# A change to a kernel

A Trainium2 kernel in raw Bass. Each change is traced through the code before it is run; then its result is given, and at the end why.

## The inputs

From the reference program:

~~~python
D_MODEL = 1024
BATCH = 1
SEQ = 512
DEPTH = 2
N_MIXERS = 3
D_FF = 2816
LN_EPS = 1e-5
ALPHA = (2 * DEPTH) ** 0.25
BETA = (8 * DEPTH) ** -0.25
GRID_W = 64
NA_HEADS = 16
NA_HEAD_DIM = D_MODEL // NA_HEADS
NA_ROWS = 8
NA_COLS = 16
NA_QB = 16
HGRN_HEAD_DIM = 128
HGRN_HEADS = D_MODEL // HGRN_HEAD_DIM
HGRN_CHUNK = 64
S5_GROUP_CH = 16
S5_STATE = 64
S5_GROUPS = D_MODEL // S5_GROUP_CH
S5_GROUP_BLOCK = 16
N_NA_LAYERS = (DEPTH + N_MIXERS - 1) // N_MIXERS
N_HGRN_LAYERS = (DEPTH + N_MIXERS - 2) // N_MIXERS
N_S5_LAYERS = (DEPTH + N_MIXERS - 3) // N_MIXERS
kernel_name = 'hybrid_na_hgrn2_s5_macaron_deepnorm_encoder'
_drawn_inputs = setup_inputs
def setup_inputs(seed: int = 0) -> dict:
    key = jax.random.key(seed)
    ks = jax.random.split(key, 24)
    d = D_MODEL
    def nrm(k, shape, s):
        return jax.random.normal(k, shape, jnp.float32) * s
    s5_shape = (N_S5_LAYERS, 2, S5_GROUPS, S5_STATE)
    n_idx = jnp.arange(S5_STATE, dtype=jnp.float32)
    return {
        'x': nrm(ks[0], (BATCH, SEQ, d), 1.0),
        'c': nrm(ks[1], (BATCH, d), 1.0),
        'ada_w': nrm(ks[2], (DEPTH, d, 9 * d), d ** -0.5),
        'ada_b': nrm(ks[3], (DEPTH, 9 * d), 0.01),
        'ln_g': 1.0 + nrm(ks[4], (DEPTH, 3, d), 0.01),
        'ln_b': nrm(ks[5], (DEPTH, 3, d), 0.01),
        'ffn_w_in': nrm(ks[6], (DEPTH, 2, d, 2 * D_FF), d ** -0.5),
        'ffn_w_out': nrm(ks[7], (DEPTH, 2, D_FF, d), BETA * D_FF ** -0.5),
        'na_w_qkv': nrm(ks[8], (N_NA_LAYERS, d, 3 * d), d ** -0.5),
        'na_rpb': nrm(ks[9], (N_NA_LAYERS, NA_HEADS, 2 * NA_ROWS - 1, 2 * NA_COLS - 1), 0.1),
        'na_w_out': nrm(ks[10], (N_NA_LAYERS, d, d), BETA * d ** -0.5),
        'hgrn_w_in': nrm(ks[11], (N_HGRN_LAYERS, d, 5 * d), d ** -0.5),
        'hgrn_lb_logits': nrm(ks[12], (2, DEPTH, d), 0.1),
        'hgrn_norm_g': 1.0 + nrm(ks[13], (N_HGRN_LAYERS, d), 0.01),
        'hgrn_w_out': nrm(ks[14], (N_HGRN_LAYERS, d, d), BETA * d ** -0.5),
        's5_a_re': -0.5 + nrm(ks[15], s5_shape, 0.01),
        's5_a_im': math.pi * n_idx + nrm(ks[16], s5_shape, 0.01),
        's5_log_dt': jax.random.uniform(ks[17], (N_S5_LAYERS, 2, S5_GROUPS), jnp.float32, math.log(1e-3), math.log(1e-1)),
        's5_b_re': nrm(ks[18], (N_S5_LAYERS, S5_GROUPS, S5_STATE, S5_GROUP_CH), (2 * S5_GROUP_CH) ** -0.5),
        's5_b_im': nrm(ks[19], (N_S5_LAYERS, S5_GROUPS, S5_STATE, S5_GROUP_CH), (2 * S5_GROUP_CH) ** -0.5),
        's5_c_re': nrm(ks[20], (N_S5_LAYERS, S5_GROUPS, S5_GROUP_CH, S5_STATE), S5_STATE ** -0.5),
        's5_c_im': nrm(ks[21], (N_S5_LAYERS, S5_GROUPS, S5_GROUP_CH, S5_STATE), S5_STATE ** -0.5),
        's5_d': nrm(ks[22], (N_S5_LAYERS, d), 1.0),
        's5_w_out': nrm(ks[23], (N_S5_LAYERS, d, 2 * d), BETA * d ** -0.5),
    }
def setup_inputs(seed=0):
    import zlib
    import numpy as np
    out = dict(_drawn_inputs(seed))
    spreads = {}
    factors = {'ada_b': 7.337, 'na_rpb': 8.0, 'hgrn_lb_logits': 8.0, 'hgrn_norm_g': 8.0}
    for name, (base, spread) in spreads.items():
        noise = np.random.default_rng([zlib.crc32(name.encode()), seed]).standard_normal(out[name].shape)
        drawn = base * np.exp(spread * noise) if base else spread * noise
        out[name] = jnp.asarray(drawn.astype(out[name].dtype))
    for name, factor in factors.items():
        out[name] = (out[name] * factor).astype(out[name].dtype)
    return out
~~~

## The kernel

This version passes the check below. Parts that the changes do not touch are left out, as marked.

~~~python
from contextlib import ExitStack
import concourse.bass as bass
from concourse import mybir
class Phase:
    def __init__(self, kind, iters, body, kt, ffn=None, layer=None, sub=None, half=None, tile0=0, mixer=None, last=False,
                 per_tile=1, ln=None):
        self.kind, self.iters, self.body, self.kt = kind, iters, body, kt
        self.ffn, self.layer, self.sub, self.half, self.tile0 = ffn, layer, sub, half, tile0
        self.mixer, self.last, self.per_tile, self.ln = mixer, last, per_tile, ln
        self.ada = None
class AdaRide:
    def __init__(self, slot0, first):
        self.slot0, self.first = slot0, first
P = 128
ALU = mybir.AluOpType
ACT = mybir.ActivationFunctionType
F32 = mybir.dt.float32
F32R = mybir.dt.float32r
BF16 = mybir.dt.bfloat16
U8 = mybir.dt.uint8
NEG = -3.0e38
T = 512
D = 1024
KT = D // P
F = 2816
FT = F // P
LAYERS = 2
MODS = 9
EPS = 1e-5
ALPHA = (2 * LAYERS) ** 0.25
GRID = 64
ROWS = T // GRID
NA_HEADS = 16
HD = D // NA_HEADS
QB = 16
CB = GRID // QB
KW = 32
KEYS = ROWS * KW
KEY_START = [0, 8, 24, 32]
VARIANT = [0, 1, 1, 2]
SHIFT = [16, 8, 0]
RPB_R, RPB_C = 15, 31
TAB_C = 64
HEADS = 8
CH = 64
NCH = T // CH
HALF_PAIRS = [12, 10]
NLN = 6
class Semaphores:
    def __init__(self, sem):
        self.w_hi_done = sem("w_hi_done")
        self.w_lo_done = sem("w_lo_done")
        self.unit_done = sem("unit_done")
        self.pair_free = sem("pair_free")
        self.silu_done = sem("silu_done")
        self.g32_done = sem("g32_done")
        self.g_hi_done = sem("g_hi_done")
        self.g_ready = sem("g_ready")
        self.y_read = sem("y_read")
        self.x_copied = sem("x_copied")
        self.zsum_done = sem("zsum_done")
        self.sq_done = sem("sq_done")
        self.qsum_done = sem("qsum_done")
        self.zeroed = sem("zeroed")
        self.stat_done = sem("stat_done")
        self.mean2_done = sem("mean2_done")
        self.var1_done = sem("var1_done")
        self.var_done = sem("var_done")
        self.sd_done = sem("sd_done")
        self.rstd_done = sem("rstd_done")
        self.cent_done = sem("cent_done")
        self.norm_done = sem("norm_done")
        self.h_hi_done = sem("h_hi_done")
        self.h_ready = sem("h_ready")
        self.x_ready = sem("x_ready")
        self.const_done = sem("const_done")
        self.small_in = sem("small_in")
        self.vec_mm = sem("vec_mm")
        self.vec_done = sem("vec_done")
        self.silu_c = sem("silu_c")
        self.lb_act = sem("lb_act")
        self.cols = sem("cols")
        self.x_loaded = sem("x_loaded")
        self.xt_mm = sem("xt_mm")
# ... lines 85 to 155 left out
def plan_phases():
    phases = []
    def add(**k):
        phases.append(Phase(**k))
    for ffn in range(4):
# ... lines 161 to 174 left out
    unit = pair = otile = stat = 0
    uses, last_user = [0] * 5, [None] * 5
    for n, ph in enumerate(phases):
        ph.n = n
        ph.u0, ph.p0, ph.y0, ph.t0 = unit, pair, otile, stat
        ph.uses, ph.last_user = list(uses), list(last_user)
        for s in range(ph.body):
            uses[s] += ph.iters
            last_user[s] = unit + (ph.iters - 1) * ph.body + s
        unit += ph.iters * ph.body
        if ph.kind == "in":
            pair += 2 * ph.iters
        if ph.kind == "out":
            otile += KT
            if ph.last:
                stat += KT
    phases[-1].units = unit
    return phases
def build(nc, x_in, c_in, ada_w, ada_b, ln_g, ln_b, ffn_w_in, ffn_w_out, na_w_qkv, na_rpb, na_w_out,
          hgrn_w_in, hgrn_lb_logits, hgrn_norm_g, hgrn_w_out, out):
    phases = plan_phases()
    ctx = ExitStack()
    with ctx:
        def sb(name, shape, dt=F32, where=ctx):
            return where.enter_context(nc.sbuf_tensor(name, shape, dt))
        x = sb("x", [P, KT, T])
        h_hi = sb("h_hi", [P, KT, T], F32R)
        h_lo = sb("h_lo", [P, KT, T], F32R)
        raw = [sb(f"raw{s}", [P, KT, P]) for s in range(4)]
        w_hi = [sb(f"w_hi{s}", [P, KT, P], F32R) for s in range(4)]
        w_lo = [sb(f"w_lo{s}", [P, KT, P], F32R) for s in range(4)]
        zt = [sb(f"zt{i}", [P, T]) for i in range(2)]
        sq = sb("sq", [P, T])
        zsum = sb("zsum", [P, T])
        qsum = sb("qsum", [P, T])
        rstd = sb("rstd", [P, T])
        var = sb("var", [P, T])
        mean2 = sb("mean2", [P, T])
        h32 = [sb(f"h32_{i}", [P, T]) for i in range(2)]
        ident = sb("ident", [P, P])
        mean_w = sb("mean_w", [P, P])
        head_w = sb("head_w", [P, P])
        one = sb("one", [P, 1])
        eps_col = sb("eps_col", [P, 1])
        vec = sb("vec", [P, 3, P])
        c_silu = sb("c_silu", [P, KT])
        mods = sb("mods", [P, LAYERS, MODS, KT])
        A = sb("A", [P, NLN, KT])
        B = sb("B", [P, NLN, KT])
        M = sb("M", [P, NLN, KT])
        AG = sb("AG", [P, NLN, KT])
        AB = sb("AB", [P, NLN, KT])
# ... lines 227 to 287 left out
        table = nc.dram_tensor("bias_rows", [NA_HEADS, RPB_R + 1, TAB_C], F32)
        ps = ctx.enter_context(nc.psum_tensor("ps", [P, 8, 512], F32))
        S = Semaphores(lambda name: ctx.enter_context(nc.semaphore(name)))
# ... lines 291 to 298 left out
        def unit_of(ph, i, s):
            return ph.u0 + ph.body * i + s
# ... lines 301 to 313 left out
        def slot_free(eng, sem, ph, i, s):
            if isinstance(i, int) and i == 0:
                if ph.last_user[s] is not None:
                    eng.wait_ge(sem, ph.last_user[s] + 1)
            else:
                eng.wait_ge(sem, unit_of(ph, i, s) - ph.body + 1)
        def lot(ph, i, s):
            return i * 16 + 16 * (ph.uses[s] + 1)
        def drive(eng, convert, finish, end, after, ride=None):
# ... lines 323 to 342 left out
        def ph_h(ph):
            return [0, 2, 3, 5][ph.ffn]
        def g_base(ph):
            return phases[ph.n - 1].p0
        @block.sync
        def _(sp):
            def load(ph, i, s):
                slot_free(sp, S.w_lo_done, ph, i, s)
                if ph.kind == "hg" and s == 4 and isinstance(i, int):
                    sp.wait_ge(S.unit_done, ph.u0)
                sp.dma_start(raw[s][:, 0:ph.kt, :], source(ph, i, s)).then_inc(S.w_loaded[s], 16)
            def ada_loads(ph, i, s, at):
                layer, m = at
                for k in (2 * s, 2 * s + 1):
                    sp.wait_ge(S.ada_step, (i + ph.ada.slot0) * 8 + k - 1)
                    sp.dma_start(ada_raw[k % 2][:], ada[layer, k, :, bass.ds(m * D, D)]).then_inc(S.ada_loaded[k % 2], 16)
            def tab_loads(i):
                for hp in range(2):
                    if not isinstance(i, int):
                        sp.wait_ge(S.bias_done, i * 2 + hp - 1)
                    sp.dma_start(tab[hp][:].rearrange("p a b -> p (a b)"),
                                 bass.AP(tensor=table, offset=i * (2 * (RPB_R + 1) * TAB_C) + hp * (RPB_R + 1) * TAB_C,
                                         ap=[[1, QB], [TAB_C, ROWS], [1, ROWS * TAB_C]])).then_inc(S.tab_loaded[hp], 16)
# ... lines 366 to 411 left out
        def _(act):
            def convert(ph, i, s):
                act.wait_ge(S.w_loaded[s], lot(ph, i, s))
                slot_free(act, S.unit_done, ph, i, s)
                nc.scalar.activation(w_hi[s][:, 0:ph.kt, :], raw[s][:, 0:ph.kt, :], ACT.Copy).then_inc(S.w_hi_done, 1)
            def finish(ph, i, s):
# ... lines 418 to 442 left out
                if ph.kind == "hg":
                    act.wait_ge(S.unit_done, unit_of(ph, i, s) + 1)
                    bank = ps[:, [0, 1, 2, 0, 1][s], :]
                    if s == 0:
                        if not (isinstance(i, int) and i == 0):
                            act.wait_ge(S.ho_ready, i)
                        nc.scalar.activation(q_raw[:], bank, ACT.Copy)
                        nc.scalar.activation(q_sig[:], bank, ACT.Sigmoid).then_inc(S.ev_done, 1)
                    if s == 1:
                        nc.scalar.activation(v_raw[:], bank, ACT.Copy).then_inc(S.ev_done, 1)
                    if s in (2, 3):
                        nc.scalar.activation(f_sig[s - 2][:], bank, ACT.Sigmoid).then_inc(S.ev_done, 1)
                    if s == 4:
                        nc.scalar.activation(gt_raw[:], bank, ACT.Copy)
                        nc.scalar.activation(gt_sig[:], bank, ACT.Sigmoid).then_inc(S.ev_done, 1)
            def wait_heads(i):
                if not (isinstance(i, int) and i == 0):
                    act.wait_ge(S.s_mm, i * 2)
            def end(ph, i):
                if ph.kind == "na":
                    act.wait_ge(S.vkey_mm, i + 1)
                    if not (isinstance(i, int) and i == 0):
                        act.wait_ge(S.pv_mm, i * 2)
                    nc.scalar.activation(v_key[:], ps[:, 5:7, :], ACT.Copy).then_inc(S.vkey_ready, 1)
                    for hp in range(2):
                        head = i * 2 + hp
# ... lines 469 to 473 left out
                    act.wait_ge(S.pt_mm, i * 2 + 2)
                    nc.scalar.activation(p_key[1][:], ps[:, 5:7, :], ACT.Copy).then_inc(S.pt_ready1, 1)
                if ph.kind == "hg":
                    act.wait_ge(S.vtok_mm, i + 1)
                    nc.scalar.activation(v_tok[:], ps[:, 3, :], ACT.Copy).then_inc(S.vtok_ready, 1)
                    for d in range(2):
                        n = i * 2 + d
                        act.wait_ge(S.f_done, n + 1)
                        nc.scalar.activation(lg[d][:], f_sig[d][:], ACT.Ln).then_inc(S.lg_done, 1)
                    for d in range(2):
# ... lines 484 to 488 left out
                        lo = 1 - d
                        nc.scalar.activation(gam[d][:, lo:lo + NCH - 1], gam_t[d][:, lo:lo + NCH - 1], ACT.Exp).then_inc(S.gam_done, 1)
                    for d in range(2):
                        act.wait_ge(S.kkt_mm, i * 2 + d + 1)
                        nc.scalar.activation(kk_tok[d][:], ps[:, 3, :], ACT.Copy).then_inc(S.kkt_ready, 1)
                    act.wait_ge(S.inter_mm, i * 2 + 2)
                    nc.scalar.activation(v_raw[:], ps[:, 7, :], ACT.Square).then_inc(S.osq_done, 1)
                    act.wait_ge(S.ms_mm, i + 1)
                    nc.scalar.activation(q_sig[:], ps[:, 3, :], ACT.Ln, bias=eps_col[:]).then_inc(S.lnv_done, 1)
                    act.wait_ge(S.lnv_done, i + 1)
                    nc.scalar.activation(q_sig[:], q_sig[:], ACT.Exp, scale=-0.5).then_inc(S.hrstd_done, 1)
            def make_h(n):
                for k in range(KT):
                    act.wait_ge(S.norm_done, n * KT + k + 1)
                    if n * KT + k >= 2:
                        act.wait_ge(S.h_ready, n * KT + k - 1)
                    nc.scalar.activation(h32[k % 2][:], x[:, k, :], ACT.Identity, bias=B[:, n, k:k + 1], scale=A[:, n, k:k + 1])
                    nc.scalar.activation(h_hi[:, k, :], x[:, k, :], ACT.Identity, bias=B[:, n, k:k + 1],
                                         scale=A[:, n, k:k + 1]).then_inc(S.h_hi_done, 1)
            def after(ph):
                if ph.kind != "out" or not ph.last:
                    return
                n = ph.ln
                act.wait_ge(S.stat_done, 2 * n + 1)
                nc.scalar.activation(mean2[:], ps[:, 6, :], ACT.Square).then_inc(S.mean2_done, 1)
                act.wait_ge(S.var_done, n + 1)
                nc.scalar.activation(var[:], var[:], ACT.Sqrt).then_inc(S.sd_done, 1)
                if n < NLN - 1:
                    make_h(n + 1)
                else:
                    for k in range(KT):
                        act.wait_ge(S.norm_done, (n + 1) * KT + k + 1)
                        nc.scalar.activation(x[:, k, :], x[:, k, :], ACT.Identity, bias=AB[:, n, k:k + 1],
                                             scale=AG[:, n, k:k + 1]).then_inc(S.fin_done, 1)
                    for t in range(T // P):
                        act.wait_ge(S.fin_mm, 2 * t + 1)
                        nc.scalar.activation(x_tok[:, t, 0:D // 2], ps[:, 2 * t, :], ACT.Copy).then_inc(S.fin_left, 1)
            act.wait_ge(S.vec_done, 1)
            nc.scalar.activation(c_silu[:], ps[:, 6, 2 * P + 40:2 * P + 48], ACT.Silu).then_inc(S.silu_c, 1)
            for k in range(KT):
                act.wait_ge(S.xt_mm, k + 1)
                nc.scalar.activation(x[:, k, :], ps[:, k % 6, :], ACT.Copy, scale=ALPHA).then_inc(S.xt_done, 1)
            act.wait_ge(S.lb_act, 1)
            nc.scalar.activation(small[:, 0], small[:, 0], ACT.Exp)
# ... lines 533 to 538 left out
        def _(dve):
            count = {"cols": 0}
            def col(ins):
                count["cols"] += 1
                ins.then_inc(S.cols, 1)
                dve.wait_ge(S.cols, count["cols"])
            def convert(ph, i, s):
                dve.wait_ge(S.w_hi_done, unit_of(ph, i, s) + 1)
                nc.vector.tensor_tensor(w_lo[s][:, 0:ph.kt, :], raw[s][:, 0:ph.kt, :], w_hi[s][:, 0:ph.kt, :].bitcast(F32),
                                        ALU.subtract).then_inc(S.w_lo_done, 1)
            def finish(ph, i, s):
                if ph.kind == "in" and s % 2 == 1:
# ... lines 551 to 557 left out
                    nc.vector.tensor_tensor(g_lo[:, bass.ds(i * 2 + par, 1)], g32[par][:],
                                            g_hi[:, bass.ds(i * 2 + par, 1)].bitcast(F32), ALU.subtract).then_inc(S.g_ready, 1)
                if ph.kind == "out" and s % ph.per_tile == ph.per_tile - 1:
                    j = s // ph.per_tile
# ... lines 562 to 565 left out
                    if not ph.last:
                        if ph.ln > 0:
                            dve.wait_ge(S.x_ready, KT * ph.ln)
                        nc.vector.scalar_tensor_tensor(out=xo, in0=ps[:, 4 + j % 2, :], scalar=m[:, bass.ds(tile, 1)], in1=xo,
                                                       op0=ALU.mult, op1=ALU.add).then_inc(S.y_read, 1)
                    else:
                        if ph.ffn is None:
                            dve.wait_ge(S.x_ready, KT * ph.ln)
                        else:
                            dve.wait_ge(S.y_read, ph.y0 + 2)
                        dve.wait_ge(S.qsum_done, tile + ph.t0 + 1)
                        nc.vector.scalar_tensor_tensor(out=zt[j % 2][:], in0=ps[:, 4 + j % 2, :], scalar=m[:, bass.ds(tile, 1)],
                                                       in1=xo, op0=ALU.mult, op1=ALU.add).then_inc(S.y_read, 1)
                        dve.wait_ge(S.y_read, tile + ph.y0 + 3)
                        nc.vector.tensor_scalar(xo, zt[j % 2][:], 1.0, None, ALU.mult).then_inc(S.x_copied, 1)
# ... lines 581 to 697 left out
            def ada_steps(slot, k, w, arrived):
# ... lines 699 to 703 left out
                else:
                    dve.wait_ge(S.ada_step, slot * 8 + k)
                    nc.vector.scalar_tensor_tensor(out=acc[:], in0=w, scalar=c_silu[:, k:k + 1], in1=acc[:],
                                                   op0=ALU.mult, op1=ALU.add).then_inc(S.ada_step, 1)
                if k == KT - 1:
                    dve.wait_ge(S.ada_step, slot * 8 + 8)
# ... lines 710 to 712 left out
            def ride_ada(ph, i, s):
                for k in (2 * s, 2 * s + 1):
                    slot = i + ph.ada.slot0
                    uses = (slot - 2) * 4 + k // 2 + 1
                    ada_steps(slot, k, ada_raw[k % 2][:], (S.ada_loaded[k % 2], uses * 16))
            def take_mods(slot, many, layer, m):
                o = mods[:, layer, m:m + many].rearrange("p a b -> p (a b)")
                dve.wait_ge(S.ada_reduced, slot + many)
                col(nc.vector.tensor_tensor(o, ps[:, 7, slot * KT:(slot + many) * KT],
                                            vec[:, layer, m * KT:(m + many) * KT], ALU.add))
            def columns(n, layer, sub):
                g = vec[:, 0, 72 + (n - 1) * KT:72 + n * KT]
                b = vec[:, 1, 72 + (n - 1) * KT:72 + n * KT]
                sc = mods[:, layer, 3 * sub + 1]
                sh = mods[:, layer, 3 * sub]
                t = small[:, 2, 0:KT]
                col(nc.vector.tensor_scalar(t, sc, 1.0, None, ALU.add))
                col(nc.vector.tensor_tensor(A[:, n], g, t, ALU.mult))
                col(nc.vector.tensor_tensor(t, b, t, ALU.mult))
                col(nc.vector.tensor_tensor(B[:, n], t, sh, ALU.add))
            def scale(n, layer, sub):
                col(nc.vector.tensor_scalar(M[:, n], mods[:, layer, 3 * sub + 2], 1.0 if sub == 1 else 0.5, None, ALU.mult))
            def low_parts(n, k):
                dve.wait_ge(S.h_hi_done, n * KT + k + 1)
                nc.vector.tensor_tensor(h_lo[:, k, :], h32[k % 2][:], h_hi[:, k, :].bitcast(F32), ALU.subtract).then_inc(S.h_ready, 1)
            def after(ph):
                if ph.ada is not None:
# ... lines 740 to 749 left out
                        scale(2, 0, 2)
                        columns(3, 1, 0)
                        scale(3, 1, 0)
                    if ph.n == 8:
                        take_mods(13, 5, 1, 4)
                        columns(4, 1, 1)
                        scale(4, 1, 1)
                        columns(5, 1, 2)
                        scale(5, 1, 2)
                if ph.kind != "out" or not ph.last:
                    return
                n = ph.ln
                dve.wait_ge(S.mean2_done, n + 1)
                dve.wait_ge(S.stat_done, 2 * n + 2)
                nc.vector.scalar_tensor_tensor(out=var[:], in0=mean2[:], scalar=-1.0, in1=ps[:, 7, :],
                                               op0=ALU.mult, op1=ALU.add).then_inc(S.var1_done, 1)
                dve.wait_ge(S.var1_done, n + 1)
                nc.vector.tensor_scalar(var[:], var[:], 0.0, EPS, ALU.max, ALU.add).then_inc(S.var_done, 1)
                def centre(k):
                    if k == 0:
                        dve.wait_ge(S.x_copied, KT * (n + 1))
                    nc.vector.tensor_tensor(x[:, k, :], x[:, k, :], ps[:, 6, :], ALU.subtract).then_inc(S.cent_done, 1)
                for k in range(3):
                    centre(k)
                dve.wait_ge(S.sd_done, n + 1)
                nc.vector.reciprocal(rstd[:], var[:]).then_inc(S.rstd_done, 1)
                dve.wait_ge(S.rstd_done, n + 1)
                for k in range(KT):
                    if k >= 3:
                        centre(k)
                    dve.wait_ge(S.cent_done, KT * n + k + 1)
                    nc.vector.tensor_tensor(x[:, k, :], x[:, k, :], rstd[:], ALU.mult).then_inc(S.norm_done, 1)
                    if k >= 1 and n < NLN - 1:
                        low_parts(n + 1, k - 1)
                if n < NLN - 1:
                    low_parts(n + 1, KT - 1)
                else:
                    for t in range(T // P):
                        dve.wait_ge(S.fin_mm, 2 * t + 2)
                        nc.vector.tensor_copy(x_tok[:, t, D // 2:D], ps[:, 2 * t + 1, :]).then_inc(S.fin_right, 1)
            nc.vector.memset(one[:], 1.0).then_inc(S.const_done, 1)
            nc.vector.memset(eps_col[:], EPS).then_inc(S.const_done, 1)
            nc.vector.memset(mean_w[:], 1.0 / D).then_inc(S.pair_free, 2)
            nc.vector.memset(head_w[:], 1.0 / P).then_inc(S.y_read, 2)
            dve.wait_ge(S.vec_mm, 1)
            for t, cols in enumerate((120, 120, 48)):
# ... lines 796 to 823 left out
            dve.wait_ge(S.xt_done, KT)
            nc.vector.tensor_copy(B[:, 0], mods[:, 0, 0]).then_inc(S.norm_done, KT)
            for k in range(KT):
                low_parts(0, k)
# ... lines 828 to 831 left out
        def _(pool):
            nc.gpsimd.memset(ident[:], 0.0).then_inc(S.hconst, 1)
            pool.wait_ge(S.hconst, 1)
            nc.gpsimd.affine_select(out=ident[:], in_=ident[:], compare_op=ALU.not_equal, fill=1.0, base=0,
                                    pattern=[[-1, P]], channel_multiplier=1).then_inc(S.const_done, 1)
            nc.gpsimd.memset(zsum[:], 0.0).then_inc(S.tab_zero, 1)
            def restart_sums(n):
                if n > 0:
                    pool.wait_ge(S.stat_done, 2 * n)
                else:
                    pool.wait_ge(S.tab_init, 16)
                nc.gpsimd.memset(zsum[:], 0.0).then_inc(S.zeroed, 1)
                nc.gpsimd.memset(qsum[:], 0.0).then_inc(S.zeroed, 1)
                pool.wait_ge(S.zeroed, 2 * (n + 1))
            def next_residual(n):
                for k in range(KT):
                    pool.wait_ge(S.h_hi_done, (n + 1) * KT + k + 1)
                    nc.gpsimd.tensor_scalar(x[:, k, :], x[:, k, :], AG[:, n, k:k + 1], AB[:, n, k:k + 1],
                                            ALU.mult, ALU.add).then_inc(S.x_ready, 1)
            def add_up(ph, i, j, tiles):
                tile = i * tiles + j
                pool.wait_ge(S.y_read, tile + ph.y0 + 3)
                pool.wait_ge(S.zsum_done, tile + ph.t0 + 1)
                nc.gpsimd.tensor_tensor(zsum[:], zsum[:], zt[j % 2][:], ALU.add).then_inc(S.zsum_done, 1)
                pool.wait_ge(S.sq_done, tile + ph.t0 + 1)
                nc.gpsimd.tensor_tensor(qsum[:], qsum[:], sq[:], ALU.add).then_inc(S.qsum_done, 1)
            def make_bias(i):
                for hp in range(2):
                    head = i * 2 + hp
                    pool.wait_ge(S.tab_loaded[hp], i * 16 + 16)
                    if not (isinstance(i, int) and i == 0):
                        pool.wait_ge(S.bias_add, head - 1)
                    for v in range(3):
                        ins = nc.gpsimd.tensor_tensor(bias[hp][:, v].rearrange("p (a b) -> p a b", b=KW),
                                                      tab[hp][:, :, SHIFT[v]:SHIFT[v] + KW], mask[:, v], ALU.add)
                    ins.then_inc(S.bias_done, 1)
            def make_mask():
                nc.gpsimd.memset(mask[:], 0.0).then_inc(S.mask_done, 1)
                tests = [(0, 0, KW, 8, -1, 71), (0, QB, KW, -8, 1, 56),
                         (1, 0, KW, 8, -1, 7), (1, 0, KW, -8, 1, 120),
                         (2, 0, QB, 8, -1, -57), (2, 0, KW, -8, 1, 184)]
                for n, (v, j0, j1, step, chan, base) in enumerate(tests):
                    pool.wait_ge(S.mask_done, n + 1)
                    part = mask[:, v, :, j0:j1]
                    nc.gpsimd.affine_select(out=part, in_=part, compare_op=ALU.is_ge, fill=NEG, base=base + step * j0 + (P - 1) * chan,
                                            pattern=[[0, ROWS], [step, j1 - j0]], channel_multiplier=-chan).then_inc(S.mask_done, 1)
                pool.wait_ge(S.mask_done, len(tests) + 1)
            def hgrn_constants():
                for d in range(2):
                    nc.gpsimd.memset(am[d][:], 0.0).then_inc(S.am_zero, 1)
                    nc.gpsimd.memset(keep[d][:], 1.0).then_inc(S.hconst, 1)
                pool.wait_ge(S.hconst, 3)
                for d in range(2):
                    first = (CH - 1) * d
                    nc.gpsimd.memset(keep[d][:].rearrange("p (c t) -> p c t", t=CH)[:, :, first:first + 1], 0.0).then_inc(S.hconst, 1)
                done = 5
                for d in range(2):
                    nc.gpsimd.memset(tri_f[:], 1.0).then_inc(S.hconst, 1)
                    done += 1
                    pool.wait_ge(S.hconst, done)
                    nc.gpsimd.affine_select(out=tri_f[:], in_=tri_f[:], compare_op=ALU.is_ge, fill=0.0, base=0,
                                            pattern=[[1 - 2 * d, P]], channel_multiplier=2 * d - 1).then_inc(S.hconst, 1)
                    done += 1
                    pool.wait_ge(S.hconst, done)
                    if d == 0:
                        nc.gpsimd.affine_select(out=tri_f[:, CH:P], in_=tri_f[:, CH:P], compare_op=ALU.is_ge, fill=0.0, base=-CH,
# ... lines 898 to 901 left out
                    done += 1
                    pool.wait_ge(S.hconst, done)
                    nc.gpsimd.tensor_copy(tri[d][:], tri_f[:]).then_inc(S.hconst, 1)
                    done += 1
                    pool.wait_ge(S.hconst, done)
                nc.gpsimd.memset(tri_f[:, 0:1], 0.0).then_inc(S.am_zero, 1)
            def gates(i):
                pool.wait_ge(S.ev_done, i * 5 + 1)
                nc.gpsimd.tensor_tensor(q_raw[:], q_raw[:], q_sig[:], ALU.mult).then_inc(S.qs_done, 1)
                pool.wait_ge(S.ev_done, i * 5 + 5)
                nc.gpsimd.tensor_tensor(gt_raw[:], gt_raw[:], gt_sig[:], ALU.mult).then_inc(S.gs_done, 1)
                for d in range(2):
                    n = i * 2 + d
                    lo = 1 - d
                    pool.wait_ge(S.qq_done, n + 1)
                    pool.wait_ge(S.gam_done, n + 1)
                    pool.wait_ge(S.gs2_done, n + 1)
                    part = lambda a: a.rearrange("p (c t) -> p c t", t=CH)[:, lo:lo + NCH - 1]
                    nc.gpsimd.tensor_tensor(part(cum[d][:]), part(e1[d][:]),
# ... lines 921 to 923 left out
            for ph in phases:
                if ph.kind == "na":
                    pool.wait_ge(S.unit_done, ph.u0)
                    make_mask()
                    make_bias(0)
                    with pool.Fori(1, ph.iters) as i:
                        make_bias(i)
                if ph.kind == "hg":
                    pool.wait_ge(S.unit_done, ph.u0)
                    hgrn_constants()
                    with pool.Fori(0, ph.iters) as i:
                        gates(i)
                if ph.kind == "out" and ph.last:
                    if first:
                        restart_sums(0)
                        nc.gpsimd.memset(sq[:], 0.0).then_inc(S.qsum_done, 2)
                        nc.gpsimd.memset(qsum[:], 0.0).then_inc(S.zsum_done, 1)
                        pool.wait_ge(S.zsum_done, 1)
                        first = False
                    else:
                        restart_sums(ph.ln)
                    tiles = ph.body // ph.per_tile
                    with pool.Fori(0, ph.iters) as i:
                        for j in range(tiles):
                            add_up(ph, i, j, tiles)
                    if ph.ln < NLN - 1:
                        next_residual(ph.ln)
        @block.tensor
        def _(pe):
            def unit(ph, i, s, bank, hi, lo, first, start, stop, ready=None, at0=0):
                pe.wait_ge(S.w_lo_done, unit_of(ph, i, s) + 1)
                for k in range(ph.kt):
                    if ready is not None:
                        pe.wait_ge(ready[0], ready[1] + k + 1)
                    a, b = hi[:, at0 + k, :], lo[:, at0 + k, :]
                    nc.tensor.matmul(ps[:, bank, :], w_hi[s][:, k, :], a, start=start and k == 0, stop=False)
                    nc.tensor.matmul(ps[:, bank, :], w_hi[s][:, k, :], b, start=False, stop=False)
                    ins = nc.tensor.matmul(ps[:, bank, :], w_lo[s][:, k, :], a, start=False, stop=stop and k == ph.kt - 1)
                ins.then_inc(S.unit_done, 1)
            def reduce_ada(slot):
                pe.wait_ge(S.acc_out_ready, slot + 1)
                for k in range(KT):
                    ins = nc.tensor.matmul(ps[:, 7, bass.ds(slot * KT + k, 1)], acc_out[:, k * P:(k + 1) * P], one[:], start=True, stop=True)
                ins.then_inc(S.ada_reduced, 1)
            def attend(i, part):
                if part == 0:
                    pe.wait_ge(S.v_ready, i + 1)
                    if not (isinstance(i, int) and i == 0):
                        pe.wait_ge(S.pt_ready1, i)
                    for w in range(CB * 2):
                        src = v_win[:, w // 2].rearrange("p a b -> p (a b)")[:, (w % 2) * P:(w % 2 + 1) * P]
                        ins = nc.tensor.transpose(ps[:, 5 + w // 4, (w % 4) * P:(w % 4 + 1) * P], src, ident[:])
# ... lines 976 to 986 left out
            def scores(i, hp):
                head = i * 2 + hp
                if hp == 1 or not (isinstance(i, int) and i == 0):
                    pe.wait_ge(S.bias_add, head)
                r = slice(64 * hp, 64 * hp + 64)
                q = q_sb[:].rearrange("p a b -> p (a b)")
                for cb in range(CB):
                    k0 = KEY_START[cb]
                    ins = nc.tensor.matmul(ps[:, 3 + cb // 2, (cb % 2) * KEYS:(cb % 2 + 1) * KEYS], q[r, (CB - 1 - cb) * P:(CB - cb) * P],
                                           k_sb[r, :, k0:k0 + KW], start=True, stop=True)
                ins.then_inc(S.s_mm, 1)
            def turn(i, hp):
                pe.wait_ge(S.p_ready, i * 2 + hp + 1)
                if hp == 0:
                    pe.wait_ge(S.vkey_ready, i + 1)
                else:
                    pe.wait_ge(S.pt_ready0, i + 1)
                for w in range(CB * 2):
                    ins = nc.tensor.transpose(ps[:, 5 + w // 4, (w % 4) * P:(w % 4 + 1) * P],
                                              p_sb[hp][:, w // 2, (w % 2) * P:(w % 2 + 1) * P], ident[:])
                ins.then_inc(S.pt_mm, 1)
# ... lines 1008 to 1020 left out
            def hgrn(i, part):
# ... lines 1022 to 1072 left out
                if part == 4:
# ... lines 1074 to 1089 left out
                    pe.wait_ge(S.osq_done, i + 1)
                    nc.tensor.matmul(ps[:, 3, :], head_w[:], v_raw[:], start=True, stop=True).then_inc(S.ms_mm, 1)
            pe.wait_ge(S.const_done, 3)
            pe.wait_ge(S.small_in, 16 * 7)
# ... lines 1094 to 1106 left out
            for ph in phases:
# ... lines 1108 to 1110 left out
                            if s % 2 == 0:
                                pe.wait_ge(S.pair_free, i * 2 + (ph.p0 + s // 2 + 1))
                            ready = (S.h_ready, ph_h(ph) * KT) if s == 0 and ph.half == 0 else None
                            unit(ph, i, s, s, h_hi, h_lo, None, True, True, ready)
                        if ph.ada is not None:
                            reduce_ada(i + ph.ada.slot0)
                if ph.kind == "out":
                    if ph.ffn is None:
                        hi, lo = (ona_hi, ona_lo) if ph.mixer == "na" else (ohg_hi, ohg_lo)
                        ready = (S.o_ready, 0) if ph.mixer == "na" else (S.ho_ready, 0)
                    else:
                        hi, lo = g_hi, g_lo
                    with pe.Fori(0, ph.iters) as i:
                        for s in range(4):
                            j = s // ph.per_tile
                            if s % ph.per_tile == 0:
                                pe.wait_ge(S.y_read, i * (4 // ph.per_tile) + (ph.y0 + j + 1))
                            if ph.ffn is None:
                                unit(ph, i, s, 4 + j % 2, hi, lo, None, True, True, ready if s == 0 else None)
                            else:
                                a = (s % 2) * ph.kt
                                unit(ph, i, s, 4 + j % 2, hi, lo, None, s % 2 == 0, s % 2 == 1,
                                     (S.g_ready, a + g_base(ph)) if s < 2 else None, a)
                    if ph.last:
                        for n, (sem, src) in enumerate(((S.zsum_done, zsum), (S.qsum_done, qsum))):
                            pe.wait_ge(sem, ph.t0 + KT + 1 + n)
                            nc.tensor.matmul(ps[:, 6 + n, :], mean_w[:], src[:], start=True, stop=True).then_inc(S.stat_done, 1)
                if ph.kind == "na":
                    def proj(i, s):
                        if isinstance(i, int):
                            ready = (S.h_ready, KT) if s == 0 else None
                        else:
                            pe.wait_ge([S.q_ready, S.k_ready, S.v_ready][s], i)
                            ready = None
                        unit(ph, i, s, s, h_hi, h_lo, None, True, True, ready)
                    for s in range(3):
                        proj(0, s)
                    with pe.Fori(1, ph.iters) as i:
                        for s in range(3):
# ... lines 1150 to 1155 left out
                    def proj(i, s):
                        u = i * 5 + s
                        if not isinstance(i, int) or s >= 3:
                            pe.wait_ge(S.ev_done, u - [1, 1, 4, 2, 2][s])
                        unit(ph, i, s, banks[s], h_hi, h_lo, None, True, True, (S.h_ready, 4 * KT) if isinstance(i, int) and s == 0 else None)
# ... lines 1161 to 1172 left out
            for t in range(T // P):
                for half in range(2):
                    for k in range(4):
                        kt = half * 4 + k
                        if t == 0:
                            pe.wait_ge(S.fin_done, kt + 1)
                        ins = nc.tensor.transpose(ps[:, 2 * t + half, k * P:(k + 1) * P], x[:, kt, t * P:(t + 1) * P], ident[:])
                    ins.then_inc(S.fin_mm, 1)
_INS = ['x', 'c', 'ada_w', 'ada_b', 'ln_g', 'ln_b', 'ffn_w_in', 'ffn_w_out', 'na_w_qkv', 'na_rpb', 'na_w_out',
        'hgrn_w_in', 'hgrn_lb_logits', 'hgrn_norm_g', 'hgrn_w_out']
_OUTS = [((1, 512, 1024), 'float32')]
def kernel(**inputs):
# ... lines 1185 to 1190 left out
    for name in _INS:
        a = _np.ascontiguousarray(inputs[name])
        arrays[f"in_{name}_dram"] = a
        args.append(nc.dram_tensor(f"in_{name}_dram", a.shape, _mybir.dt.from_np(a.dtype), kind="ExternalInput").ap())
    for i, (shape, dtype) in enumerate(_OUTS):
        dt = _mybir.dt.from_np(_np.dtype(dtype))
        args.append(nc.dram_tensor(f"out_{i}_dram", shape, dt, kind="ExternalOutput").ap())
# ... lines 1198 to 1202 left out
~~~

## The check

Each version is built for the chip and then run in the instruction-level simulator with its race detector on. The run must end, and the outputs must be finite and agree with the reference within bounds. A version can fail by a data race, a semaphore race, a deadlock, NaN or inf, wrong values, a read of memory that it has not written, or a refusal by the build. The simulator fills memory that was never written with NaN and refuses most reads of bytes that still belong to an earlier tile. The race detector takes semaphore waits and drains, with what follows from them, as order. Queue order serves between TensorE's matmuls and transposes, except in the row-tile case below; on another engine it does not order a compute instruction's write after an earlier compute instruction's read, whatever the distance. It also counts as data races, when nothing orders them, two engines on one PSUM bank and 32-partition quadrant, reads included; two matmuls from different row tiles of one tiling mode into one bank and quadrant; and two Pool instructions in which different Q7 cores both read or both write the same 16 partitions, the cores being counted from each operand's start partition. A wait on an engine's compute instruction covers its earlier compute instructions. Most reads of SBUF or PSUM bytes last written under another tensor's name are refused, padding included.

## Change 1, to the kernel above

~~~diff
--- before.py
+++ after.py
@@ -46,6 +46,7 @@
 NCH = T // CH
 HALF_PAIRS = [12, 10]
 NLN = 6
+DVE_CENTRED = 4
 class Semaphores:
     def __init__(self, sem):
         self.w_hi_done = sem("w_hi_done")
@@ -64,11 +65,11 @@
         self.zeroed = sem("zeroed")
         self.stat_done = sem("stat_done")
         self.mean2_done = sem("mean2_done")
-        self.var1_done = sem("var1_done")
+        self.mean_copied = sem("mean_copied")
         self.var_done = sem("var_done")
-        self.sd_done = sem("sd_done")
         self.rstd_done = sem("rstd_done")
         self.cent_done = sem("cent_done")
+        self.pool_cent_done = sem("pool_cent_done")
         self.norm_done = sem("norm_done")
         self.h_hi_done = sem("h_hi_done")
         self.h_ready = sem("h_ready")
@@ -187,7 +188,7 @@
         if ph.kind == "out":
             otile += KT
             if ph.last:
-                stat += KT
+                stat += KT - 1
     phases[-1].units = unit
     return phases
 def build(nc, x_in, c_in, ada_w, ada_b, ln_g, ln_b, ffn_w_in, ffn_w_out, na_w_qkv, na_rpb, na_w_out,
@@ -210,6 +211,7 @@
         rstd = sb("rstd", [P, T])
         var = sb("var", [P, T])
         mean2 = sb("mean2", [P, T])
+        mean = sb("mean", [P, T])
         h32 = [sb(f"h32_{i}", [P, T]) for i in range(2)]
         ident = sb("ident", [P, P])
         mean_w = sb("mean_w", [P, P])
@@ -511,8 +513,7 @@
                 n = ph.ln
                 act.wait_ge(S.stat_done, 2 * n + 1)
                 nc.scalar.activation(mean2[:], ps[:, 6, :], ACT.Square).then_inc(S.mean2_done, 1)
-                act.wait_ge(S.var_done, n + 1)
-                nc.scalar.activation(var[:], var[:], ACT.Sqrt).then_inc(S.sd_done, 1)
+                nc.scalar.activation(mean[:], ps[:, 6, :], ACT.Copy).then_inc(S.mean_copied, 1)
                 if n < NLN - 1:
                     make_h(n + 1)
                 else:
@@ -759,28 +760,35 @@
                 if ph.kind != "out" or not ph.last:
                     return
                 n = ph.ln
+                def centre(k):
+                    nc.vector.tensor_tensor(x[:, k, :], x[:, k, :], ps[:, 6, :], ALU.subtract).then_inc(S.cent_done, 1)
+                def normalise(k):
+                    if k < DVE_CENTRED:
+                        dve.wait_ge(S.cent_done, DVE_CENTRED * n + k + 1)
+                    else:
+                        dve.wait_ge(S.pool_cent_done, (KT - DVE_CENTRED) * n + k - DVE_CENTRED + 1)
+                    nc.vector.tensor_tensor(x[:, k, :], x[:, k, :], rstd[:], ALU.mult).then_inc(S.norm_done, 1)
+                dve.wait_ge(S.x_copied, KT * (n + 1))
+                dve.wait_ge(S.stat_done, 2 * n + 1)
+                centre(0)
                 dve.wait_ge(S.mean2_done, n + 1)
                 dve.wait_ge(S.stat_done, 2 * n + 2)
-                nc.vector.scalar_tensor_tensor(out=var[:], in0=mean2[:], scalar=-1.0, in1=ps[:, 7, :],
-                                               op0=ALU.mult, op1=ALU.add).then_inc(S.var1_done, 1)
-                dve.wait_ge(S.var1_done, n + 1)
-                nc.vector.tensor_scalar(var[:], var[:], 0.0, EPS, ALU.max, ALU.add).then_inc(S.var_done, 1)
-                def centre(k):
-                    if k == 0:
-                        dve.wait_ge(S.x_copied, KT * (n + 1))
-                    nc.vector.tensor_tensor(x[:, k, :], x[:, k, :], ps[:, 6, :], ALU.subtract).then_inc(S.cent_done, 1)
-                for k in range(3):
-                    centre(k)
-                dve.wait_ge(S.sd_done, n + 1)
-                nc.vector.reciprocal(rstd[:], var[:]).then_inc(S.rstd_done, 1)
+                nc.vector.scalar_tensor_tensor(out=var[:], in0=ps[:, 7, :], scalar=EPS, in1=mean2[:],
+                                               op0=ALU.add, op1=ALU.subtract).then_inc(S.var_done, 1)
+                dve.wait_ge(S.var_done, n + 1)
+                nc.vector.tensor_scalar(rstd[:], var[:], EPS, None, ALU.max).then_inc(S.rstd_done, 1)
+                centre(1)
                 dve.wait_ge(S.rstd_done, n + 1)
-                for k in range(KT):
-                    if k >= 3:
+                normalise(0)
+                normalise(1)
+                for k in range(2, KT):
+                    if k < DVE_CENTRED:
                         centre(k)
-                    dve.wait_ge(S.cent_done, KT * n + k + 1)
-                    nc.vector.tensor_tensor(x[:, k, :], x[:, k, :], rstd[:], ALU.mult).then_inc(S.norm_done, 1)
-                    if k >= 1 and n < NLN - 1:
-                        low_parts(n + 1, k - 1)
+                    if n < NLN - 1:
+                        low_parts(n + 1, k - 2)
+                    normalise(k)
+                if n < NLN - 1:
+                    low_parts(n + 1, KT - 2)
                 if n < NLN - 1:
                     low_parts(n + 1, KT - 1)
                 else:
@@ -848,12 +856,17 @@
                     pool.wait_ge(S.h_hi_done, (n + 1) * KT + k + 1)
                     nc.gpsimd.tensor_scalar(x[:, k, :], x[:, k, :], AG[:, n, k:k + 1], AB[:, n, k:k + 1],
                                             ALU.mult, ALU.add).then_inc(S.x_ready, 1)
+            def centre(n):
+                pool.wait_ge(S.x_copied, KT * (n + 1))
+                pool.wait_ge(S.mean_copied, n + 1)
+                for k in range(DVE_CENTRED, KT):
+                    nc.gpsimd.tensor_tensor(x[:, k, :], x[:, k, :], mean[:], ALU.subtract).then_inc(S.pool_cent_done, 1)
             def add_up(ph, i, j, tiles):
                 tile = i * tiles + j
                 pool.wait_ge(S.y_read, tile + ph.y0 + 3)
                 pool.wait_ge(S.zsum_done, tile + ph.t0 + 1)
                 nc.gpsimd.tensor_tensor(zsum[:], zsum[:], zt[j % 2][:], ALU.add).then_inc(S.zsum_done, 1)
-                pool.wait_ge(S.sq_done, tile + ph.t0 + 1)
+                pool.wait_ge(S.sq_done, tile + ph.ln * KT + 1)
                 nc.gpsimd.tensor_tensor(qsum[:], qsum[:], sq[:], ALU.add).then_inc(S.qsum_done, 1)
             def make_bias(i):
                 for hp in range(2):
@@ -943,23 +956,37 @@
                     else:
                         restart_sums(ph.ln)
                     tiles = ph.body // ph.per_tile
-                    with pool.Fori(0, ph.iters) as i:
+                    with pool.Fori(0, ph.iters - 1) as i:
                         for j in range(tiles):
                             add_up(ph, i, j, tiles)
+                    for j in range(tiles - 1):
+                        add_up(ph, ph.iters - 1, j, tiles)
+                    centre(ph.ln)
                     if ph.ln < NLN - 1:
                         next_residual(ph.ln)
         @block.tensor
         def _(pe):
-            def unit(ph, i, s, bank, hi, lo, first, start, stop, ready=None, at0=0):
+            def unit(ph, i, s, bank, hi, lo, first, start, stop, ready=None, at0=0, between=None):
                 pe.wait_ge(S.w_lo_done, unit_of(ph, i, s) + 1)
                 for k in range(ph.kt):
                     if ready is not None:
                         pe.wait_ge(ready[0], ready[1] + k + 1)
+                    if between is not None and k == ph.kt - 2:
+                        between(ph)
                     a, b = hi[:, at0 + k, :], lo[:, at0 + k, :]
                     nc.tensor.matmul(ps[:, bank, :], w_hi[s][:, k, :], a, start=start and k == 0, stop=False)
                     nc.tensor.matmul(ps[:, bank, :], w_hi[s][:, k, :], b, start=False, stop=False)
                     ins = nc.tensor.matmul(ps[:, bank, :], w_lo[s][:, k, :], a, start=False, stop=stop and k == ph.kt - 1)
                 ins.then_inc(S.unit_done, 1)
+            def sums_of_seven(ph):
+                for n, (sem, src) in enumerate(((S.zsum_done, zsum), (S.qsum_done, qsum))):
+                    pe.wait_ge(sem, ph.t0 + KT - 1 + 1 + n)
+                    nc.tensor.matmul(ps[:, 6 + n, :], mean_w[:], src[:], start=True, stop=False)
+            def last_tile_sums(ph):
+                pe.wait_ge(S.y_read, ph.y0 + KT + 2)
+                nc.tensor.matmul(ps[:, 6, :], mean_w[:], zt[1][:], start=False, stop=True).then_inc(S.stat_done, 1)
+                pe.wait_ge(S.sq_done, (ph.ln + 1) * KT)
+                nc.tensor.matmul(ps[:, 7, :], mean_w[:], sq[:], start=False, stop=True).then_inc(S.stat_done, 1)
             def reduce_ada(slot):
                 pe.wait_ge(S.acc_out_ready, slot + 1)
                 for k in range(KT):
@@ -1120,21 +1147,23 @@
                         ready = (S.o_ready, 0) if ph.mixer == "na" else (S.ho_ready, 0)
                     else:
                         hi, lo = g_hi, g_lo
-                    with pe.Fori(0, ph.iters) as i:
+                    def units(i, between=None):
                         for s in range(4):
                             j = s // ph.per_tile
                             if s % ph.per_tile == 0:
                                 pe.wait_ge(S.y_read, i * (4 // ph.per_tile) + (ph.y0 + j + 1))
+                            mid = between if s == 3 else None
                             if ph.ffn is None:
-                                unit(ph, i, s, 4 + j % 2, hi, lo, None, True, True, ready if s == 0 else None)
+                                unit(ph, i, s, 4 + j % 2, hi, lo, None, True, True, ready if s == 0 else None, 0, mid)
                             else:
                                 a = (s % 2) * ph.kt
                                 unit(ph, i, s, 4 + j % 2, hi, lo, None, s % 2 == 0, s % 2 == 1,
-                                     (S.g_ready, a + g_base(ph)) if s < 2 else None, a)
+                                     (S.g_ready, a + g_base(ph)) if s < 2 else None, a, mid)
+                    with pe.Fori(0, ph.iters - 1 if ph.last else ph.iters) as i:
+                        units(i)
                     if ph.last:
-                        for n, (sem, src) in enumerate(((S.zsum_done, zsum), (S.qsum_done, qsum))):
-                            pe.wait_ge(sem, ph.t0 + KT + 1 + n)
-                            nc.tensor.matmul(ps[:, 6 + n, :], mean_w[:], src[:], start=True, stop=True).then_inc(S.stat_done, 1)
+                        units(ph.iters - 1, sums_of_seven)
+                        last_tile_sums(ph)
                 if ph.kind == "na":
                     def proj(i, s):
                         if isinstance(i, int):
~~~

### Trace

1. Hunks in order.
- Adds constant `DVE_CENTRED = 4`.
- Semaphores: `var1_done` and `sd_done` go; `mean_copied` and `pool_cent_done` come.
- `plan_phases`: `stat` grows by 7 per LN, so `ph.t0` = 7n.
- New SBUF tensor `mean`, 2 KiB per partition.
- ACT `after`: the Sqrt on `var` goes; a Copy of PSUM bank 6 into `mean` comes.
- DVE `after`: `centre(0)` moves ahead of the variance; tiles 0..3 are centred here; `var`/`rstd` arithmetic is rewritten; `low_parts` is shifted.
- Pool: `centre(n)` for tiles 4..7; `sq_done` target becomes `ph.ln * KT`; the last tile's `add_up` is dropped.
- PE: a `between` hook; `sums_of_seven` and `last_tile_sums` on banks 6 and 7; the last trip is unrolled.

2. Do the sum counters still meet? The printed seeds are `zsum_done` 1 and `qsum_done` 2. Pool now makes 7 adds per LN: mixer phases have 4 tiles per trip and 2 trips, FFN phases 2 tiles and 4 trips, and `range(tiles - 1)` on the last trip drops only tile 7. For LN n, after the adds `zsum_done` is 1+7n+7 and PE's `wait_ge(sem, ph.t0 + KT - 1 + 1 + n)` asks 7n+8. `qsum_done` is 2+7n+7 = 7n+9, asked 7n+9. `sq_done` still counts eight per LN, which `ph.ln * KT` matches: LN 1 tile 0 asks 9. The counts agree.

3. Is the last tile added correctly? `y_read` starts at 2, so tile 7 brings it to `y0 + 10`; `ph.y0 + KT + 2` is that value. Tile 7 has j = 1 (FFN) or 3 (mixer), both `zt[1]`. `sq` waits for `(ph.ln + 1) * KT`. The group in bank 6 has its start matmul in `sums_of_seven`, then `start=False`. The Trainium skill's PSUM page says `first_mm` clears only its own bank, so the open group in bank 5 is untouched. This closes.

4. Can PE hang in the hook? It stops at `k == ph.kt - 2` of s = 3, waiting for tile 6. Tile 6's unit was issued earlier on PE (s = 1 in FFN, s = 2 in mixers), and DVE's wait for tile 6 is `qsum_done >= 7n+7`, which five adds supply. ACT's order of converts and finishes in `drive` is left out, so nothing printed shows a cycle.

5. Are `zt`, `sq` and `zsum` reused safely in the next LN? DVE's `after` waits for `stat_done >= 2n+2`, which follows PE's reads of `zt[1]` and `sq`. Pool's `restart_sums` waits for `stat_done >= 2n` of the earlier LNs, covering the earlier PE matmuls on `zsum` and `qsum`. ACT's later `sq` writes follow `norm_done`, which follows DVE's wait. Ordered.

6. Pool's centring: it waits for `x_copied >= KT * (n + 1)`, so every tile of `x` is written, and for `mean_copied >= n + 1`, so `mean` is written before its first read. Operands are all SBUF, legal for Pool. DVE's `normalise(4)` asks `pool_cent_done >= 4n+1`, which matches. The next write of `mean` comes after these reads through `norm_done`.

7. Pipeline of `low_parts`: at k = 2, two `norm_done` have been posted, ACT's make_h for tile 0 proceeds, and `low_parts(n + 1, 0)` meets its `h_hi_done`. ACT at k = 2 needs `h_ready >= (n+1)*KT + 1`, supplied by that call. At k = 7 DVE does `low_parts` 5, then the tail does 6 and 7. No cycle.

8. Now bank 6 after the statistics. PE increments `stat_done` to 2n+1 when the bank is final. For n = 0 that is 1. ACT: `act.wait_ge(S.stat_done, 2 * n + 1)`, then Square reads `ps[:, 6, :]`, then Copy reads `ps[:, 6, :]`. DVE: `dve.wait_ge(S.x_copied, KT * (n + 1))`, `dve.wait_ge(S.stat_done, 2 * n + 1)`, then `centre(0)` reads `ps[:, 6, :]`. Is there an order between DVE's read and ACT's? In the earlier version every `centre` came after `dve.wait_ge(S.mean2_done, n + 1)`, and ACT read bank 6 only with the Square, so the read was ordered. Here that wait stands after `centre(0)`. `x_copied` comes from DVE itself and says nothing of ACT's Square. ACT does not wait for `cent_done`. Both engines are released by the same value, `stat_done` = 1.

9. Does a later wait cover the rest? `mean2_done` is attached to the Square, so it says nothing of the following Copy. DVE's `centre(1)`, `(2)` and `(3)` read bank 6 after `mean2_done` and `rstd_done`, with no wait for `mean_copied`. `centre(1)` in particular is issued before any Pool or ACT result that follows the Copy. So the Copy is unordered against it as well. Both accesses span 128 partitions, so all four quadrants are shared. The skill's PSUM page states that ScalarE read against VectorE read on one bank and quadrant raises `PSUM_COLLISION`, and the check counts reads. This is a data race in every LN.

10. The variance arithmetic, too. `var` = (bank 7 + EPS) - mean², one PSUM operand, legal. Then `tensor_scalar(rstd[:], var[:], EPS, None, ALU.max)`: `rstd` = max(var, EPS). The Sqrt and `nc.vector.reciprocal` are both removed and nothing printed replaces them, so `x` would be multiplied by the variance instead of its inverse root. With `x` scaled by `ALPHA` = 1.414 the variance is about 2 or more, where the correct factor is about 0.7 or less. The output would be far from the reference.

11. Remaining: `DVE_CENTRED * n + k + 1` for `cent_done` is 4 per LN, which matches. `mean` adds 2 KiB; the total cannot be formed from the printed lines.

12. Forecast: two faults stand. The unordered ACT and DVE reads of bank 6 hold on every schedule and arise at the first LN, during the run. The missing inverse square root would give wrong values. The first failure is expected to be the bank conflict between `centre(0)` and ACT's Square or Copy.

Verdict before the run: it fails with a data race (chance of passing: 2 in 100).

### Result

The version failed with a data race.

~~~text
PsumBankConflict: PSUM bank conflict (core 0): Activation READ(ps) and the earlier DVE READ(ps) both use PSUM bank 6, partitions 0-31, and nothing orders them: the earlier instruction is DVE instruction #338 and engine Activation is only synchronized with DVE instructions through #336.
Prior Instruction I-3674 : DVE TensorTensor wait:S[stat_done]>=1 out=[dt.float32@x_set:[[4096, 128], [1, 512]]] in=[dt.float32@x_set:[[4096, 128], [1, 512]], dt.float32@ps_set+3072:[[4096, 128], [1, 512]]] op=AluOpType.subtract  update:S[cent_done]++1
Current Instruction I-1642 : ACT Activation wait:S[stat_done]>=1 out=[dt.float32@mean2_set:[[512, 128], [1, 512]]] in=[dt.float32@ps_set+3072:[[4096, 128], [1, 512]], 0, 1, 0] func=ActivationFunctionType.Square  update:S[mean2_done]++1
  Fi
~~~

## Trying a fix

Step 8 found this at LN 0: #338 is DVE's `centre(0)`, I-3674, and I-1642 is ACT's Square, both released by `stat_done` 1. The message is cut at "Fi". A `mean_copied` wait also covers step 9's Copy; step 10's missing inverse root is mended too.

~~~diff
--- before.py
+++ after.py
@@ -68,4 +68,5 @@
         self.mean_copied = sem("mean_copied")
         self.var_done = sem("var_done")
+        self.sd_done = sem("sd_done")
         self.rstd_done = sem("rstd_done")
         self.cent_done = sem("cent_done")
@@ -515,4 +516,6 @@
                 nc.scalar.activation(mean2[:], ps[:, 6, :], ACT.Square).then_inc(S.mean2_done, 1)
                 nc.scalar.activation(mean[:], ps[:, 6, :], ACT.Copy).then_inc(S.mean_copied, 1)
+                act.wait_ge(S.rstd_done, 2 * n + 1)
+                nc.scalar.activation(var[:], rstd[:], ACT.Sqrt).then_inc(S.sd_done, 1)
                 if n < NLN - 1:
                     make_h(n + 1)
@@ -771,4 +774,5 @@
                 dve.wait_ge(S.x_copied, KT * (n + 1))
                 dve.wait_ge(S.stat_done, 2 * n + 1)
+                dve.wait_ge(S.mean_copied, n + 1)
                 centre(0)
                 dve.wait_ge(S.mean2_done, n + 1)
@@ -779,5 +783,7 @@
                 nc.vector.tensor_scalar(rstd[:], var[:], EPS, None, ALU.max).then_inc(S.rstd_done, 1)
                 centre(1)
-                dve.wait_ge(S.rstd_done, n + 1)
+                dve.wait_ge(S.sd_done, n + 1)
+                nc.vector.reciprocal(rstd[:], var[:]).then_inc(S.rstd_done, 1)
+                dve.wait_ge(S.rstd_done, 2 * n + 2)
                 normalise(0)
                 normalise(1)
~~~

The Copy follows the Square on ACT, so `mean_copied` orders both before every DVE centring. `rstd_done` now rises twice per LN: 2n+1 releases Sqrt, 2n+2 releases `normalise(0)`. `sd_done` orders Sqrt before the reciprocal; no wait runs in a circle. No SBUF is added, one semaphore is. The remaining risk is the left-out ACT `finish`, whose waits on `ph.t0` would have to fit seven adds per LN. Chance of passing: 85 in 100.

The patched version passed the check.

The run confirms that the patched version passes; it was not run on a chip. The patch cures the fault: `mean_copied` orders ACT's Square and Copy before every DVE centring. The inverse root came in the same patch, so no run tested either part alone. It gives up `centre(0)` overlapping ACT's reads of bank 6, and the removal of ACT's Sqrt. ACT could instead wait for `cent_done` at `DVE_CENTRED * n + 1` ahead of the Square, but that orders `centre(0)` alone: `centre(1)` would still need a wait for `mean_copied`, since `mean2_done` does not cover the Copy.

## Why change 1 failed

The deciding rule comes from the check: two engines on one bank and quadrant conflict, reads included. Before the change, the wait on `mean2_done` ahead of the first `centre` kept the reads apart.

A chip would be exposed too. The Trainium skill's PSUM page says ScalarE read with VectorE read there mostly returns wrong data when they overlap. Whether they overlap in this kernel was not tried on a chip.

The trace in hindsight. The forecast was right, and step 8 decided it.

Step 9 is false in "`centre(1)`, `(2)` and `(3)` read bank 6 after `mean2_done` and `rstd_done`". The wait `dve.wait_ge(S.rstd_done, n + 1)` stands after `centre(1)`, so only (2) and (3) follow it. Its claim that ACT's Copy is unordered against `centre(1)` holds, but the message does not name that pair. The step also overlooks that, while `n < NLN - 1`, a wait does cover the Copy before `centre(3)`: `low_parts(n + 1, 0)` stands ahead of it and waits for `h_hi_done` from ACT's `make_h`, which follows the Copy.

Step 10's missing inverse root was real in the failing version but not reached, so no run shows its wrong values. The patched version has the root: `ACT.Sqrt` from `rstd` into `var`, then `reciprocal` back into `rstd`.

Step 5's "ACT's later `sq` writes" rests on left-out lines, and step 4 leans on the left-out `drive`.

To carry over. When a PSUM access on one engine is moved ahead of a wait, check whether that wait was the only order against another engine's access to the same bank and quadrant, since unordered accesses by two engines conflict there, reads included.
